# A change to a kernel

A Trainium2 kernel in raw Bass. Each change is traced through the code before it is run; then its result is given, and at the end why.

## The inputs

From the reference program:

~~~python
D_MODEL = 1024
BATCH = 1
SEQ = 256
DEPTH = 2
CHUNK = 64
Q_BLOCK = 128
HEAD_DIM = 64
EPS = 1e-6
ROPE_THETA = 500000.0
ROPE_DIMS = HEAD_DIM // 4
A_HEADS = 4
A_VDIM = 2 * HEAD_DIM
B_HEADS = 8
B_LEFT_CHUNKS = 8
B_BAND = (B_LEFT_CHUNKS + 1) * CHUNK
REL_CLIP = 128
C_HEADS = 8
BRANCH_WIDTH = 512
N_BRANCH = 3
PEER_HEADS = 8
N_KEYS = 128
N_EXPERTS = N_KEYS * N_KEYS
PEER_QDIM = 256
PEER_HALF = PEER_QDIM // 2
PEER_TOPK = 16
PEER_TOKEN_BLOCK = 128
A_QK_W = A_HEADS * 2 * HEAD_DIM
A_V_W = A_HEADS * A_VDIM
B_W = B_HEADS * HEAD_DIM
C_W = C_HEADS * HEAD_DIM
GATE_W = N_BRANCH * D_MODEL
SPLIT_SIZES = (A_QK_W, A_QK_W, A_V_W, B_W, B_W, B_W, C_W, C_W, C_W, GATE_W)
SPLIT_POINTS = tuple(int(v) for v in np.cumsum(SPLIT_SIZES)[:-1])
IN_COLS = sum(SPLIT_SIZES)
kernel_name = 'hybrid_diff_band_stickbreak_peer'
_drawn_inputs = setup_inputs
def setup_inputs(seed: int = 0) -> dict:
    key = jax.random.key(seed)
    ks = jax.random.split(key, 20)
    nrm = lambda k, shape, sc: jax.random.normal(k, shape, jnp.float32) * sc
    gain = lambda k, shape: 1.0 + 0.02 * jax.random.normal(k, shape, jnp.float32)
    return {
        'x': nrm(ks[0], (BATCH, SEQ, D_MODEL), 1.0),
        'norm1_g': gain(ks[1], (DEPTH, D_MODEL)),
        'w_in': nrm(ks[2], (DEPTH, D_MODEL, IN_COLS), D_MODEL ** -0.5),
        'a_qnorm_g': gain(ks[3], (DEPTH, HEAD_DIM)),
        'a_knorm_g': gain(ks[4], (DEPTH, HEAD_DIM)),
        'lam_q1': nrm(ks[5], (DEPTH, HEAD_DIM), 0.1),
        'lam_k1': nrm(ks[6], (DEPTH, HEAD_DIM), 0.1),
        'lam_q2': nrm(ks[7], (DEPTH, HEAD_DIM), 0.1),
        'lam_k2': nrm(ks[8], (DEPTH, HEAD_DIM), 0.1),
        'a_subln_g': gain(ks[9], (DEPTH, A_VDIM)),
        'b_qnorm_g': gain(ks[10], (DEPTH, HEAD_DIM)),
        'b_knorm_g': gain(ks[11], (DEPTH, HEAD_DIM)),
        'b_rel_bias': nrm(ks[12], (DEPTH, B_HEADS, 2 * REL_CLIP + 1), 0.1),
        'w_branch': nrm(ks[13], (DEPTH, N_BRANCH, BRANCH_WIDTH, D_MODEL), BRANCH_WIDTH ** -0.5),
        'w_out': nrm(ks[14], (DEPTH, D_MODEL, D_MODEL), D_MODEL ** -0.5),
        'norm2_g': gain(ks[15], (DEPTH, D_MODEL)),
        'peer_wq': nrm(ks[16], (DEPTH, D_MODEL, PEER_HEADS * PEER_QDIM), D_MODEL ** -0.5),
        'peer_subkeys': nrm(ks[17], (DEPTH, 2, PEER_HEADS, N_KEYS, PEER_HALF), PEER_HALF ** -0.5),
        'peer_u': nrm(ks[18], (DEPTH, N_EXPERTS, D_MODEL), D_MODEL ** -0.5),
        'peer_v': nrm(ks[19], (DEPTH, N_EXPERTS, D_MODEL), PEER_HEADS ** -0.5),
    }
def setup_inputs(seed=0):
    import zlib
    import numpy as np
    out = dict(_drawn_inputs(seed))
    spreads = {}
    factors = {'b_qnorm_g': 4.161, 'b_knorm_g': 4.197}
    for name, (base, spread) in spreads.items():
        noise = np.random.default_rng([zlib.crc32(name.encode()), seed]).standard_normal(out[name].shape)
        drawn = base * np.exp(spread * noise) if base else spread * noise
        out[name] = __import__('jax').numpy.asarray(drawn.astype(out[name].dtype))
    for name, factor in factors.items():
        out[name] = (out[name] * factor).astype(out[name].dtype)
    return out
~~~

## The kernel

This version passes the check below. Parts that the changes do not touch are left out, as marked.

~~~python
import math
from contextlib import ExitStack
import numpy as np
import concourse.bass as bass
from concourse import mybir
D, T, LAYERS = 1024, 256, 2
P = 128
TT = T // P
KC = D // P
HD = 64
A_HEADS, B_HEADS, C_HEADS = 4, 8, 8
PEER_HEADS, KEYS, TOPK = 8, 128, 16
REL = 128
SLOTS, SLOT = 4, 1024
N_QKV, N_GATE, N_BR, N_OUT, N_WQ = 36, 24, 12, 8, 16
N_STREAM = N_QKV + N_GATE + N_BR + N_OUT + N_WQ
PAIRS = KEYS // 2
EARLY = 18
FILL = 32
KEPT = FILL + EARLY
LATE = PAIRS - KEPT
N_EARLY = 2 * EARLY
N_LAYER = N_STREAM + 4 * PAIRS
N_POOL = N_EARLY + 2
N_DVE = N_LAYER - N_POOL
N_FILL = N_STREAM - 2
N_LATE = N_FILL + 2 * FILL
N_V = N_LATE + 4 * LATE
GROUPS = T // 4
ROUNDS = N_LAYER // SLOTS
N_USED = 27 + 12 + 6 + 8
UP_ORDER = (2, 1, 0)
EPS = 1e-6
SCALE = HD ** -0.5
NEG = -1e30
C_N1, C_N2, C_SUB, C_LAMI, C_OML, C_COS, C_SIN = 0, 8, 16, 17, 18, 19, 35
C_GAIN, C_LAM = 51, 307
N_PAR = 563
TOK, VV, QKT, GATE, YT, MRG, BIAS, SCR = 0, 6144, 9216, 15360, 21504, 24576, 26624, 28672
ROPE, LAMW, PAR, MASKS = MRG, MRG + 256, SCR + 3072, SCR + 3072 + 608
SRING, PTR, YSQ, YAN, UPT = 0, 1536, 2560, 3584, 4608
PQT, SSB, CAND, EQ, TOPV, TOPI, TOPF, BV, BEST_D = (
    0, 4096, 9216, 11264, 13312, 13824, 14336, 14848, 16384)
class Signal:
    def __init__(self, sem, per_layer, start=0):
        self.sem, self.per_layer, self.start = sem, per_layer, start
    def at(self, layer, n):
        return layer * self.per_layer + (self.start + n)
class Count:
    def __init__(self):
        self.n = 0
    def one(self, ins):
        self.n += 1
def build(nc, x_in, stream, w_u, w_v, subk, params, bias_in, out):
    F = mybir.dt.float32
    FR = mybir.dt.float32r
    U32 = mybir.dt.uint32
    BF = mybir.dt.bfloat16
    ALU = mybir.AluOpType
    ACT = mybir.ActivationFunctionType
    AX = mybir.AxisListType
    ctx = ExitStack()
    with ctx:
        def sb(name, shape, dt=F):
            return ctx.enter_context(nc.sbuf_tensor(name, shape, dt))
        def sem(name):
            return ctx.enter_context(nc.semaphore(name))
        def overlay(*tensors):
            with ExitStack() as region:
                return [region.enter_context(nc.sbuf_tensor(n, shape, dt)) for n, shape, dt in tensors]
# ... lines 71 to 79 left out
        ya_rs = sb("ya_rs", [P, 2, 4])
        lam = sb("lam", [P, 8])
        gsum = sb("gsum", [P, 8])
        ginv = sb("ginv", [P, 8])
        raw = sb("raw", [P, SLOTS, SLOT])
        w_hi = sb("w_hi", [P, SLOTS, SLOT], FR)
        w_lo = sb("w_lo", [P, SLOTS, SLOT], FR)
        hT_hi = sb("hT_hi", [P, KC, T], FR)
        hT_lo = sb("hT_lo", [P, KC, T], FR)
        hot = overlay(("hot_0", [P, 2, 4, KEYS], F), ("hot_1", [P, 2, 4, KEYS], F))
        wgt_hi, wgt_lo = overlay(("wgt_hi", [P, 2, 512], FR), ("wgt_lo", [P, 2, 512], FR))
        sb("hot_or_wgt", [P, 2 * 2 * 4 * KEYS])
        x = sb("x", [P, TT, D])
        route, = overlay(("route", [P, 3, T], F))
        act_h = sb("act_h", [P, 2, 512])
        _, m_hi, m_lo = overlay(("at_tok", [P, TOK + 8], F), ("m_hi", [P, KC, T], FR), ("m_lo", [P, KC, T], FR))
        _, y_hi, y_lo = overlay(("at_qkt", [P, QKT], F), ("y_hi", [P, 3, 4, T], FR), ("y_lo", [P, 3, 4, T], FR))
        arena = sb("arena", [P, KEYS * T])
        ps = ctx.enter_context(nc.psum_tensor("ps", [P, 8, 512], F))
        def view(off, *shape):
            n = int(np.prod(shape))
            v = arena[:, off:off + n]
            names = "abcd"[:len(shape)]
            if len(shape) == 1:
                return v
            spec = f"p ({' '.join(names)}) -> p {' '.join(names)}"
            return v.rearrange(spec, **dict(zip(names, shape)))
# ... lines 107 to 140 left out
        G = view(0, KEYS, T)
# ... lines 142 to 149 left out
        hi_ready = Signal(sem("hi_ready"), N_LAYER, SLOTS)
        w_ready = Signal(sem("w_ready"), N_DVE, SLOTS)
        early_ready = Signal(sem("early_ready"), N_POOL)
# ... lines 153 to 219 left out
        route_ready = Signal(sem("route_ready"), 2)
        hot_ready = Signal(sem("hot_ready"), GROUPS)
# ... lines 222 to 228 left out
        dve_chain, act_chain, pool_chain = sem("dve_chain"), sem("act_chain"), sem("pool_chain")
        dve_loop = sem("dve_loop")
        seen_sp, seen_dve, seen_pool, seen_pe = sem("seen_sp"), sem("seen_dve"), sem("seen_pool"), sem("seen_pe")
        stored = sem("stored")
        M_CT, M_G0, M_CZ, M_G4, M_ABT, M_G8 = 18, 22, 26, 32, 36, 44
        def proj_bank(m):
            if m >= M_G8:
                return (1, 1, 0, 1)[m - M_G8]
            return m % 8 if m < 18 else (m - 18) % 4
        def gate_m(g):
            return (M_G0, M_G4, M_G8)[g // 4] + g % 4
# ... lines 240 to 254 left out
        SCORE_BANK = (2, 6)
        GATE_STEPS = (0, 1, 2, 3, 7, 8, 11, 12)
        def by_head(i):
            return (i % 8) // 4, i % 4
        def fill_key(pair):
            return KEYS - N_EARLY - 2 * (pair + 1)
        def c_heads(c):
            if c < 2:
                return 1, c, [c + 2 * j for j in range(4)]
            par_, g = (c - 2) % 2, (c - 2) // 2
            return 0, par_, [par_ + 4 * g, par_ + 4 * g + 2]
        block = ctx.enter_context(nc.Block())
        @block.sync
        def _(sp):
            sp.dma_start(x[:], x_in).then_inc(x_loaded, 16)
            def load(layer, n, slot, source, signal=w_ready):
                sp.wait_ge(signal.sem, signal.at(layer, n))
                sp.sem_inc(seen_sp, 1)
                sp.dma_start(raw[:, slot, :], source).then_inc(w_loaded[slot].sem, 16)
            with sp.Fori(0, LAYERS) as layer:
                with sp.Fori(0, N_STREAM // SLOTS) as r:
                    for k in range(SLOTS):
                        load(layer, r * SLOTS + (k + 1 - SLOTS), k,
                             stream[bass.ds(layer * N_STREAM + (r * SLOTS + k), 1), :, :].rearrange(
                                 "a p n -> p (a n)"))
                def load_u(j, n, slot, signal=w_ready):
                    load(layer, n, slot, w_u[bass.ds(layer * KEYS + j, 1), :, :].rearrange("a p n -> p (a n)"), signal)
                def load_v(j, n, slot):
                    load(layer, n, slot, w_v[bass.ds(layer, 1), :, bass.ds(j, 1), :].rearrange(
                        "a p b n -> p (a b n)"))
                for i in range(SLOTS):
                    load_u(KEYS - N_EARLY + i, N_STREAM + i + 1 - SLOTS, i)
                with sp.Fori(1, N_EARLY // SLOTS) as r:
                    for i in range(SLOTS):
                        load_u(r * SLOTS + (KEYS - N_EARLY + i), r * SLOTS + (i + 1 - SLOTS), i, early_ready)
                for n in range(2 * FILL):
                    if n < SLOTS + 2:
                        load_u(fill_key(n // 2) + n % 2, N_EARLY + n + 1 - SLOTS, n % SLOTS, early_ready)
                    else:
                        load_u(fill_key(n // 2) + n % 2, N_FILL + n + 1 - SLOTS, n % SLOTS)
                for i in range(SLOTS):
                    load_u(i, N_LATE + i + 1 - SLOTS, i)
                for e in range(2):
                    load_v(e, N_LATE + 1 + e, e)
                with sp.Fori(1, LATE - 1) as p:
                    for e in range(2):
                        load_u(p * 2 + (2 + e), p * 4 + (N_LATE - 1 + e), 2 + e)
                    for e in range(2):
                        load_v(p * 2 + e, p * 4 + (N_LATE + 1 + e), e)
                for e in range(2):
                    load_v(2 * LATE - 2 + e, N_V - 5 + e, 2 + e)
# ... lines 306 to 312 left out
        def _(pool):
            own = Count()
            def fill(t, value):
                own.one(nc.gpsimd.memset(t, value).then_inc(pool_chain, 1))
            fill(ident[:], 0.0)
            fill(blockmask[:], 0.0)
            fill(half_neg[:], -0.5)
            pool.wait_ge(pool_chain, own.n)
            own.one(nc.gpsimd.affine_select(out=ident[:], in_=ident[:], compare_op=ALU.not_equal, fill=1.0,
                                              base=0, pattern=[[-1, P]], channel_multiplier=1).then_inc(pool_chain, 1))
            own.one(nc.gpsimd.memset(blockmask[0:64, P + 64:2 * P], NEG).then_inc(pool_chain, 1))
            own.one(nc.gpsimd.iota(iota[:], pattern=[[1, P]], base=0, channel_multiplier=0,
                                     allow_small_or_imprecise_dtypes=True).then_inc(pool_chain, 1))
            pool.wait_ge(pool_chain, own.n)
            pool.sem_inc(constants, 1)
            pool.wait_ge(pool_chain, own.n)
            pool.sem_clear(pool_chain)
            own.n = 0
            with pool.Fori(0, LAYERS) as layer:
                pool.wait_ge(layer_done.sem, layer_done.at(layer, 0))
                pool.sem_inc(seen_pool, 1)
                def inverse_root(dst, src, count, wait_for, n, ready):
                    pool.wait_ge(wait_for.sem, wait_for.at(layer, n))
                    pool.sem_inc(seen_pool, 1)
                    own.one(nc.gpsimd.tensor_scalar(dst, src, 1.0 / count, EPS, ALU.mult, ALU.add).then_inc(pool_chain, 1))
                    pool.wait_ge(pool_chain, own.n)
                    nc.gpsimd.tensor_tensor(dst, dst, half_neg[:, 0:dst.shape[-1]], ALU.pow
                                            ).then_inc(ready.sem, 1)
                for t in range(TT):
                    inverse_root(rstd[:, t:t + 1], ssq[:, t:t + 1], D, squared, t + 1, rstd_ready)
                for mask in (ones, strict, below):
                    own.one(nc.gpsimd.memset(mask, 1.0).then_inc(pool_chain, 1))
                pool.wait_ge(pool_chain, own.n)
                own.one(nc.gpsimd.affine_select(out=strict, in_=strict, compare_op=ALU.is_gt, fill=0.0, base=0,
                                                pattern=[[1, P]], channel_multiplier=-1).then_inc(pool_chain, 1))
                nc.gpsimd.affine_select(out=below, in_=below, compare_op=ALU.is_gt, fill=0.0, base=0,
                                        pattern=[[-1, P]], channel_multiplier=1).then_inc(masks_ready.sem, 1)
                pool.wait_ge(bias_loaded.sem, bias_loaded.at(layer, 16))
                pool.sem_inc(seen_pool, 1)
                nc.gpsimd.tensor_tensor(bias[:], bias[:],
                                        blockmask[:].unsqueeze(1).broadcast_to([P, B_HEADS, 2 * P]),
                                        ALU.add).then_inc(bias_ready.sem, 1)
                def mask_keeps():
                    for i in range(2):
                        pool.wait_ge(logs_summed.sem, logs_summed.at(layer, i + 1))
                        pool.sem_inc(seen_pool, 1)
                        if i == 0:
                            pool.wait_ge(masks_ready.sem, masks_ready.at(layer, 1))
                            pool.sem_inc(seen_pool, 1)
                            blocks = ce[:, 0:2, :].rearrange("p a (h q) -> p (a h) q", q=P)
# ... lines 363 to 368 left out
                                                strict.unsqueeze(1).broadcast_to([P, blocks.shape[1], P]), ALU.mult
                                                ).then_inc(keep_ready.sem, 1)
                for i in range(8):
                    inverse_root(qk_rs[:, i, :], qk_ss[:, i, :], HD, ss_ready, i + 1, qkrs_ready)
                mask_keeps()
                for t in range(TT):
                    inverse_root(ya_rs[:, t, :], ya_ss[:, t, :], P, ya_ssr, t + 1, ya_rsr)
                for t in range(TT):
                    inverse_root(rstd[:, t:t + 1], ssq[:, t:t + 1], D, squared, TT + t + 1, rstd_ready)
                with pool.Fori(0, N_EARLY // SLOTS) as r:
                    for i in range(SLOTS):
                        pool.wait_ge(hi_ready.sem, hi_ready.at(layer, r * SLOTS + (N_STREAM + i + 1)))
                        pool.sem_inc(seen_pool, 1)
                        nc.gpsimd.tensor_tensor(w_lo[:, i, :], raw[:, i, :], w_hi[:, i, :].bitcast(F), ALU.subtract
                                                ).then_inc(early_ready.sem, 1)
                for e in range(2):
                    pool.wait_ge(hi_ready.sem, hi_ready.at(layer, N_STREAM + N_EARLY + e + 1))
                    pool.sem_inc(seen_pool, 1)
                    nc.gpsimd.tensor_tensor(w_lo[:, e, :], raw[:, e, :], w_hi[:, e, :].bitcast(F), ALU.subtract
                                            ).then_inc(early_ready.sem, 1)
                pool.wait_ge(pool_chain, own.n)
                pool.sem_clear(pool_chain)
                own.n = 0
        @block.tensor
        def _(pe):
            mm = nc.tensor.matmul
            for s in (h_mm, v_mm, g_mm):
                pe.sem_inc(s.sem, s.start)
            def product(out_, left, right, start, stop, group=False):
                mm(out_, left[0], right[0], start=start, stop=False, skip_group_check=group)
                mm(out_, left[0], right[1], start=False, stop=False, skip_group_check=group)
                return mm(out_, left[1], right[0], start=False, stop=stop, skip_group_check=group)
            pe.wait_ge(constants, 1)
            def transposes(dst, src, count):
                for q in range(count):
                    last = nc.tensor.transpose(dst[:, q * P:(q + 1) * P], src[:, q * P:(q + 1) * P], ident[:])
                return last
            with pe.Fori(0, LAYERS) as layer:
                def norm_transposes(which):
                    for n in range(4):
                        t, half = n // 2, n % 2
                        if half == 0:
                            pe.wait_ge(xs_ready.sem, xs_ready.at(layer, 2 * which + t + 1))
                        transposes(ps[:, n, :], xs[:, t, half * 512:(half + 1) * 512], 4
                                   ).then_inc(normT_mm.sem, 1)
                def by_token(lhs, bank, n0, signal, first_wait, lhs_wait=lambda k: None):
                    for k in range(4):
                        pe.wait_ge(w_ready.sem, w_ready.at(layer, n0 + k + 1))
                        lhs_wait(k)
                        for t in range(TT):
# ... lines 419 to 429 left out
                def by_feature(bank, n0, signal, parts=(0, 1)):
                    for c2 in parts:
                        pe.wait_ge(w_ready.sem, w_ready.at(layer, n0 + c2 + 1))
                        for kc in range(KC):
                            last = product(ps[:, bank, c2 * T:(c2 + 1) * T],
                                           [w[:, (n0 + c2) % SLOTS, kc * P:(kc + 1) * P] for w in (w_hi, w_lo)],
                                           [h[:, kc, :] for h in (hT_hi, hT_lo)], start=(kc == 0), stop=(kc == KC - 1))
                        last.then_inc((w_used if c2 == 0 else signal).sem, 1)
# ... lines 438 to 440 left out
                    def bank_free(t):
                        if 2 * cb + t >= 8:
                            pe.wait_ge(proj_ev.sem, proj_ev.at(layer, 2 * cb + t - 7))
                    by_token((hT_hi, hT_lo), lambda t: proj_bank(2 * cb + t), 4 * cb, proj_mm, bank_free)
                def feature_tile(m, ten, t):
                    transposes(ps[:, proj_bank(m), :], tok[:, ten, t, :], 4).then_inc(proj_mm.sem, 1)
# ... lines 447 to 449 left out
                def gate_tiles(g0):
                    for g in range(g0, g0 + 4):
                        pe.wait_ge(proj_ev.sem, proj_ev.at(layer, gate_m(g) - 3))
                        by_feature(proj_bank(gate_m(g)), N_QKV + 2 * g, proj_mm)
# ... lines 454 to 493 left out
                def score(i):
                    t, ch = by_head(i)
                    q_, k_ = (0, 1) if i < 8 else (2, 3)
                    for c in range(2):
                        rows = slice(64 * c, 64 * c + 64)
                        last = mm(ps[:, SCORE_BANK[i % 2] + c, 0:(t + 1) * P],
                                  qkT[rows, q_, ch, t * P:(t + 1) * P], qkT[rows, k_, ch, 0:(t + 1) * P],
                                  start=True, stop=True)
                    last.then_inc(score_mm.sem, 1)
                def prob_transposes(i):
                    t, _ = by_head(i)
                    pe.wait_ge(prob_ready.sem, prob_ready.at(layer, i + 1))
                    if i >= 2:
                        pe.wait_ge(probT_ready.sem, probT_ready.at(layer, i - 1))
                    elif i == 0:
                        pe.wait_ge(yc_ready.sem, yc_ready.at(layer, 2))
                    for c in range(1 if i < 8 else 2):
                        last = transposes(ps[:, 4 + i % 2, c * (t + 1) * P:(c + 1) * (t + 1) * P],
                                          sring[:, i % 3, c, :], t + 1)
                    last.then_inc(probT_mm.sem, 1)
# ... lines 514 to 569 left out
                for c in range(2):
                    by_token((m_hi, m_lo), lambda t: 4 + 2 * c + t, N_STREAM - N_WQ - N_OUT + 4 * c, wout_mm,
                             lambda t: None,
                             lambda k: pe.wait_ge(merged_ready.sem, merged_ready.at(layer, k + 1)) if c == 0 else None)
                norm_transposes(1)
                pe.wait_ge(hT_ready.sem, hT_ready.at(layer, 8))
# ... lines 576 to 589 left out
                with pe.Fori(0, EARLY // 2) as r:
                    for k in range(2):
                        pe.wait_ge(early_gelu.sem, early_gelu.at(layer, r * 2 + (k - 1)))
                        for e in range(2):
                            pe.wait_ge(early_ready.sem, early_ready.at(layer, r * SLOTS + (2 * k + e + 1)))
                            for kc in range(KC):
                                last = product(ps[:, 2 + k, e * T:(e + 1) * T],
# ... lines 597 to 599 left out
                        last.then_inc(early_mm.sem, 1)
                def route_transposes(t):
                    pe.wait_ge(rt_ready.sem, rt_ready.at(layer, t + 1))
                    transposes(ps[:, t, :], rt_tok[:, t, :, :].rearrange("p a b -> p (a b)"), 3
                               ).then_inc(rtT_mm.sem, 1)
                def gate_group(n, k):
                    pe.wait_ge(hot_weighted.sem, hot_weighted.at(layer, n + 1))
                    pe.wait_ge(g_ready.sem, g_ready.at(layer, n - 1))
                    for q in range(4):
                        last = mm(ps[:, k, q * P:(q + 1) * P], hot[k][:, 0, q, :], hot[k][:, 1, q, :],
                                  start=True, stop=True)
                    last.then_inc(g_mm.sem, 1)
                def fill_slot(u, k, e, first=False):
                    if first:
                        pe.wait_ge(early_ready.sem, early_ready.at(layer, N_EARLY + e + 1))
                    else:
                        pe.wait_ge(w_ready.sem, w_ready.at(layer, u * 2 + (N_FILL + e + 1)))
                    for kc in range(KC):
                        last = product(ps[:, 2 + k, e * T:(e + 1) * T],
                                       [w[:, 2 * k + e, kc * P:(kc + 1) * P] for w in (w_hi, w_lo)],
                                       [h[:, kc, :] for h in (hT_hi, hT_lo)], start=(kc == 0), stop=(kc == KC - 1))
                    last.then_inc(fill_mm.sem, 1)
                def fill_pair(u, k):
                    pe.wait_ge(fill_used.sem, fill_used.at(layer, u - 1))
                    for e in range(2):
                        fill_slot(u, k, e)
                        gate_group(u * 2 + e, e)
                route_transposes(0)
                pe.wait_ge(early_gelu.sem, early_gelu.at(layer, EARLY - 1))
                fill_slot(0, 0, 0, first=True)
                route_transposes(1)
                gate_group(0, 0)
                fill_slot(0, 0, 1, first=True)
                gate_group(1, 1)
                pe.wait_ge(early_gelu.sem, early_gelu.at(layer, EARLY))
                pe.sem_inc(seen_pe, 1)
                with pe.Fori(0, FILL // 2 - 1) as it:
                    fill_pair(it * 2 + 1, 1)
                    fill_pair(it * 2 + 2, 0)
                fill_pair(FILL - 1, 1)
                def hidden(p, k, slot, n):
                    pe.wait_ge(gelu_ready.sem, gelu_ready.at(layer, p - 1))
                    for e in range(2):
                        pe.wait_ge(w_ready.sem, w_ready.at(layer, n + (e + 1)))
                        for kc in range(KC):
                            last = product(ps[:, k, e * T:(e + 1) * T],
                                           [w[:, slot + e, kc * P:(kc + 1) * P] for w in (w_hi, w_lo)],
                                           [h[:, kc, :] for h in (hT_hi, hT_lo)], start=(kc == 0), stop=(kc == KC - 1))
                    last.then_inc(h_mm.sem, 1)
                def expert_out(p, k, slot, n, first=False, final=False):
                    pe.wait_ge(wgt_ready.sem, wgt_ready.at(layer, p + 1))
                    for e in range(2):
                        pe.wait_ge(w_ready.sem, w_ready.at(layer, n + (e + 1)))
                        for t in range(TT):
                            for half in range(2):
                                last = product(ps[:, 4 + 2 * t + half, :],
                                               [w[:, k, e * T + t * P:e * T + (t + 1) * P] for w in (wgt_hi, wgt_lo)],
                                               [w[:, slot + e, half * 512:(half + 1) * 512] for w in (w_hi, w_lo)],
                                               start=(first and e == 0), stop=(final and e == 1),
                                               group=True)
                    last.then_inc(v_mm.sem, 1)
                def u_and_v(p, k, first=False):
                    hidden(p + 1, 1 - k, 2, p * 4 + (N_LATE + 2))
                    expert_out(p, k, 0, p * 4 + (N_LATE + 4), first)
# ... lines 664 to 676 left out
        def _(act):
# ... lines 678 to 683 left out
            with act.Fori(0, LAYERS) as layer:
                def load_small():
                    act.wait_ge(wgt_ready.sem, wgt_ready.at(layer, 0))
                    act.dma_start(par[:], params[bass.ds(layer, 1), :, :].rearrange("a p n -> p (a n)")
                                  ).then_inc(par_loaded.sem, 16)
                    act.dma_start(bias[:].rearrange("p a b -> p (a b)"),
                                  bias_in[bass.ds(layer, 1), :, :].rearrange("a p n -> p (a n)")
                                  ).then_inc(bias_loaded.sem, 16)
                def split(n):
                    if n < SLOTS:
                        act.wait_ge(v_mm.sem, v_mm.at(layer, n // 2 - 1))
                    else:
                        sig, count = used(n - SLOTS)
                        act.wait_ge(sig.sem, sig.at(layer, count))
                    w = w_loaded[n % SLOTS]
                    act.wait_ge(w.sem, w.at(layer, 16 * (n // SLOTS + 1)))
                    f(w_hi[:, n % SLOTS, :], raw[:, n % SLOTS, :], ACT.Copy).then_inc(hi_ready.sem, 1)
                def square_sums(done, n):
                    for t in range(TT):
                        act.wait_ge(done.sem, done.at(layer, n + t))
                        f(nsq[:, t, :], x[:, t, :], ACT.Square, accum_out=ssq[:, t:t + 1]
                          ).then_inc(squared.sem, 1)
                def norm_rows(which):
                    for t in range(TT):
                        act.wait_ge(rstd_ready.sem, rstd_ready.at(layer, 2 * which + t + 1))
                        f(xs[:, t, :], x[:, t, :], ACT.Copy, scale=rstd[:, t:t + 1]).then_inc(xs_ready.sem, 1)
                    for n in range(4):
                        t, half = n // 2, n % 2
                        act.wait_ge(gained.sem, gained.at(layer, 4 * which + n + 1))
                        f(hT_hi[:, 4 * half:4 * half + 4, t * P:(t + 1) * P],
                          htmp[:, n, :].rearrange("p (a b) -> p a b", a=4), ACT.Copy).then_inc(hT_hi_ready.sem, 1)
# ... lines 715 to 734 left out
                def take_feature_tile(m, ten, t):
                    act.wait_ge(proj_mm.sem, proj_mm.at(layer, m + 1))
                    f(qkT[:, ten, :, t * P:(t + 1) * P], ps[:, proj_bank(m), :].rearrange("p (a b) -> p a b", a=4),
                      ACT.Copy).then_inc(proj_ev.sem, 1)
                def take_gate(g):
                    act.wait_ge(proj_mm.sem, proj_mm.at(layer, gate_m(g) + 1))
                    f(gates[:, 2 * g:2 * g + 2, :], ps[:, proj_bank(gate_m(g)), :].rearrange(
                        "p (a b) -> p a b", a=2), ACT.Copy).then_inc(proj_ev.sem, 1)
                def take_gates(g0):
                    for g in range(g0, g0 + 4):
                        for k in range(2):
                            split(N_QKV + 2 * g + k + SLOTS)
                        take_gate(g)
# ... lines 748 to 780 left out
                def take_probT(i):
                    t, _ = by_head(i)
                    n = (1 if i < 8 else 2) * (t + 1) * P
                    act.wait_ge(probT_mm.sem, probT_mm.at(layer, i + 1))
                    if i >= 2:
                        act.wait_ge(mix_mm.sem, mix_mm.at(layer, i - 1))
                    f(ptr[:, i % 2, 0:n], ps[:, 4 + i % 2, 0:n], ACT.Copy).then_inc(probT_ready.sem, 1)
                def take_yb(t):
                    act.wait_ge(mix_mm.sem, mix_mm.at(layer, 12 + 4 * t))
                    f(yT[:, 1, :, t * P:(t + 1) * P], ps[:, t, :].rearrange("p (a b) -> p a b", a=4), ACT.Copy
                      ).then_inc(yb_ready.sem, 1)
# ... lines 792 to 823 left out
                def split_e(slot, rnd, sig, count):
                    act.wait_ge(sig.sem, sig.at(layer, count))
                    act.wait_ge(w_loaded[slot].sem, w_loaded[slot].at(layer, rnd * 16 + 16))
                    f(w_hi[:, slot, :], raw[:, slot, :], ACT.Copy).then_inc(hi_ready.sem, 1)
                for n in range(N_WQ // 2):
# ... lines 829 to 835 left out
                    f(pqT[:, 2 * n:2 * n + 2, :], ps[:, 4 + n % 4, :].rearrange("p (a b) -> p a b", a=2),
                      ACT.Copy).then_inc(pq_ready.sem, 1)
                for n in range(8):
                    act.wait_ge(s_mm.sem, s_mm.at(layer, n + 1))
                    f(scores[:, n // 4, (n % 4) * 4:(n % 4) * 4 + 4, :],
                      ps[:, n, :].rearrange("p (a b) -> p a b", a=4), ACT.Copy).then_inc(s_ready.sem, 1)
                def early_pair(q, k, rnd, first=False, between=()):
                    for e in range(2):
                        sig, count = used(N_STREAM - 2 + e) if first else (early_mm, q)
                        split_e(2 * (1 - k) + e, rnd, sig, count)
                    for t in between:
                        exponents(t)
                    act.wait_ge(early_mm.sem, early_mm.at(layer, q + 1))
                    at = KEYS - N_EARLY
                    f(G[:, at:at + 2, :] if first else G[:, bass.ds(q * 2 + at, 2), :],
                      ps[:, 2 + k, :].rearrange("p (a b) -> p a b", a=2), ACT.Gelu).then_inc(early_gelu.sem, 1)
                def early_pairs(q0, count):
                    with act.Fori(0, count // 2) as r:
                        for k in range(2):
                            early_pair(r * 2 + (q0 + k), 1 - k, r + (N_STREAM // SLOTS + (q0 + k + 1) // 2))
                def exponents(t):
                    act.wait_ge(best_ready.sem, best_ready.at(layer, t + 1))
                    f(bd[:, t, :], bd[:, t, :], ACT.Exp).then_inc(best_exp.sem, 1)
# ... lines 859 to 862 left out
                def fill_split(n, sig, count):
                    split_e(n % SLOTS, (N_STREAM + N_EARLY + n) // SLOTS, sig, count)
                for e in range(2):
                    fill_split(e, early_mm, EARLY - 1)
                act.wait_ge(early_mm.sem, early_mm.at(layer, EARLY))
                f(G[:, KEYS - 2:KEYS, :], ps[:, 3, :].rearrange("p (a b) -> p a b", a=2), ACT.Gelu
                  ).then_inc(early_gelu.sem, 1)
                for e in range(2):
                    fill_split(2 + e, early_mm, EARLY)
                for t in range(TT):
                    act.wait_ge(rtT_mm.sem, rtT_mm.at(layer, t + 1))
                    f(route[:, :, t * P:(t + 1) * P], ps[:, t, 0:3 * P].rearrange("p (a b) -> p a b", a=3),
                      ACT.Copy).then_inc(route_ready.sem, 1)
                act.wait_ge(route_ready.sem, route_ready.at(layer, 2))
                def weigh_hot(n):
                    act.wait_ge(hot_ready.sem, hot_ready.at(layer, n + 1))
                    for q in range(4):
                        row = hot[n % 2][:, 0, q, :]
                        last = f(row, row, ACT.Copy, scale=route[:, 2, 4 * n + q:4 * n + q + 1])
                    last.then_inc(hot_weighted.sem, 1)
                def take_group(n):
                    act.wait_ge(kept_done.sem, kept_done.at(layer, n + 1))
                    top = fill_key(n // 2 - 1)
                    f(G[:, 0:top, 4 * n:4 * n + 4],
                      ps[:, n % 2, :].rearrange("p (t j) -> p j t", t=4)[:, 0:top, :], ACT.Copy
                      ).then_inc(g_ready.sem, 1)
                for n in range(2):
                    weigh_hot(n)
# ... lines 891 to 906 left out
                FIRST = (N_STREAM + N_EARLY + 2 * FILL) // SLOTS
                def experts(p, k, first=False):
                    rnd = p + FIRST
                    if not first:
                        for e in range(2):
                            split_e(2 + e, rnd, h_mm, p + 1)
                    act.wait_ge(h_mm.sem, h_mm.at(layer, p + 1))
                    act.wait_ge(wgt_ready.sem, wgt_ready.at(layer, p - 1))
                    f(act_h[:, k, :], ps[:, k, :], ACT.Gelu).then_inc(gelu_ready.sem, 1)
                    for e in range(2):
                        sig, count = (h_mm, 1) if first else (v_mm, p)
                        split_e(e, rnd + 1, sig, count)
# ... lines 919 to 934 left out
        def _(dve):
# ... lines 936 to 941 left out
            with dve.Fori(0, LAYERS) as layer:
                def split(n):
                    for i in n:
                        dve.wait_ge(hi_ready.sem, hi_ready.at(layer, i + 1))
                        v.tensor_tensor(w_lo[:, i % SLOTS, :], raw[:, i % SLOTS, :],
                                        w_hi[:, i % SLOTS, :].bitcast(F), ALU.subtract).then_inc(w_ready.sem, 1)
# ... lines 948 to 979 left out
                def head_sums(i):
                    dve.wait_ge(sq_ready.sem, sq_ready.at(layer, i + 1))
                    v.tensor_reduce(qk_ss[:, i, :], sq[:, i, :].rearrange("p (h d) -> p h d", h=8), AX.X, ALU.add
                                    ).then_inc(ss_ready.sem, 1)
# ... lines 984 to 1080 left out
                def ya_sums(t):
                    dve.wait_ge(ya_sq.sem, ya_sq.at(layer, t + 1))
                    v.tensor_reduce(ya_ss[:, t, :], ysq[:, t, :].rearrange("p (h d) -> p h d", h=4), AX.X, ALU.add
                                    ).then_inc(ya_ssr.sem, 1)
                def ya_norm(t):
                    dve.wait_ge(ya_rsr.sem, ya_rsr.at(layer, t + 1))
                    v.tensor_tensor(yan[:, t, :].rearrange("p (h d) -> p h d", h=4),
                                    ps[:, t, :].rearrange("p (h d) -> p h d", h=4),
                                    ya_rs[:, t, :].unsqueeze(2).broadcast_to([P, 4, P]), ALU.mult
                                    ).then_inc(ya_normed.sem, 1)
# ... lines 1091 to 1102 left out
                def split_outputs(b, done):
                    dve.wait_ge(done.sem, done.at(layer, 2))
                    own.one(v.tensor_copy(y_hi[:, b, :, :], yT[:, b, :, :]).then_inc(dve_chain, 1))
                    dve.wait_ge(dve_chain, own.n)
                    v.tensor_tensor(y_lo[:, b, :, :], yT[:, b, :, :], y_hi[:, b, :, :].bitcast(F), ALU.subtract
                                    ).then_inc(y_split.sem, 1)
# ... lines 1109 to 1137 left out
                def add_out(n):
                    c, t = n // 2, n % 2
                    dve.wait_ge(wout_mm.sem, wout_mm.at(layer, n + 1))
                    v.tensor_tensor(x[:, t, c * 512:(c + 1) * 512], x[:, t, c * 512:(c + 1) * 512],
                                    ps[:, 4 + n, :], ALU.add).then_inc(x_mid.sem, 1)
# ... lines 1143 to 1184 left out
                def places(t):
# ... lines 1186 to 1194 left out
                    for s in range(2):
                        own.one(v.tensor_tensor(chosen, pabf[:, s].unsqueeze(3).broadcast_to([P, 8, 16, 16]),
                                                iota[:, 0:16].unsqueeze(1).unsqueeze(1).broadcast_to([P, 8, 16, 16]),
                                                ALU.is_equal).then_inc(dve_chain, 1))
                        dve.wait_ge(dve_chain, own.n)
                        own.one(v.tensor_tensor(eq[:], chosen,
                                                keys[:, :, s, :].unsqueeze(2).broadcast_to([P, 8, 16, 16]),
                                                ALU.mult).then_inc(dve_chain, 1))
                        dve.wait_ge(dve_chain, own.n)
                        own.one(v.tensor_reduce(rt_tok[:, t, s, :].rearrange("p (h k) -> p h k", h=8), eq[:], AX.X,
                                                ALU.add).then_inc(dve_chain, 1))
                def weights(t):
                    dve.wait_ge(best_exp.sem, best_exp.at(layer, t + 1))
                    if t:
                        dve.wait_ge(rt_ready.sem, rt_ready.at(layer, t))
                    own.one(v.tensor_reduce(gsum[:], bd[:, t, :].rearrange("p (h k) -> p h k", h=8), AX.X, ALU.add).then_inc(dve_chain, 1))
                    dve.wait_ge(dve_chain, own.n)
                    own.one(v.reciprocal(ginv[:], gsum[:]).then_inc(dve_chain, 1))
                    dve.wait_ge(dve_chain, own.n)
                    v.tensor_tensor(rt_tok[:, t, 2, :].rearrange("p (h k) -> p h k", h=8),
                                    bd[:, t, :].rearrange("p (h k) -> p h k", h=8),
                                    ginv[:].unsqueeze(2).broadcast_to([P, 8, 16]), ALU.mult
                                    ).then_inc(rt_ready.sem, 1)
# ... lines 1218 to 1222 left out
                weights(1)
                def split_e(n, slot):
                    dve.wait_ge(hi_ready.sem, hi_ready.at(layer, n + (N_POOL + 1)))
                    v.tensor_tensor(w_lo[:, slot, :], raw[:, slot, :], w_hi[:, slot, :].bitcast(F), ALU.subtract
                                    ).then_inc(w_ready.sem, 1)
                def make_hot(n):
                    tokens = slice(4 * n, 4 * n + 4)
                    v.tensor_tensor(hot[n % 2][:], iota[:].unsqueeze(1).unsqueeze(1).broadcast_to([P, 2, 4, KEYS]),
                                    route[:, 0:2, tokens].unsqueeze(3).broadcast_to([P, 2, 4, KEYS]),
                                    ALU.is_equal).then_inc(hot_ready.sem, 1)
                def keep(n):
                    dve.wait_ge(g_mm.sem, g_mm.at(layer, n + 1))
                    top = fill_key(n // 2 - 1)
                    kept = G[:, top:KEYS, 4 * n:4 * n + 4]
                    v.tensor_tensor(kept, kept, ps[:, n % 2, :].rearrange("p (t j) -> p j t", t=4)[:, top:KEYS, :],
                                    ALU.mult).then_inc(kept_done.sem, 1)
                def weigh_fill(u):
                    built = 8 * (u + 1)
                    dve.wait_ge(g_ready.sem, g_ready.at(layer, 2 * u + 2))
                    dve.wait_ge(fill_gelu.sem, fill_gelu.at(layer, u + 1))
                    pair = G[:, fill_key(u):fill_key(u) + 2, 0:built]
                    v.tensor_tensor(pair, pair, ps[:, 2 + u % 2, :].rearrange("p (a b) -> p a b", a=2)[:, :, 0:built],
                                    ALU.mult).then_inc(fill_used.sem, 1)
                split_e(N_FILL + 2, 2)
                dve.wait_ge(route_ready.sem, route_ready.at(layer, 2))
                dve.sem_inc(seen_dve, 1)
                for n in range(2):
                    make_hot(n)
                dve.wait_ge(early_gelu.sem, early_gelu.at(layer, EARLY))
                for u in range(FILL):
                    last_pair = u == FILL - 1
                    keep(2 * u)
                    if not last_pair:
                        make_hot(2 * u + 2)
                    split_e(N_FILL + 2 * u + 3, (2 * u + 3) % SLOTS)
                    keep(2 * u + 1)
                    if not last_pair:
                        make_hot(2 * u + 3)
                    weigh_fill(u)
                    if not last_pair:
                        split_e(N_FILL + 2 * u + 4, (2 * u + 4) % SLOTS)
                def weigh(p, k, at):
                    dve.wait_ge(gelu_ready.sem, gelu_ready.at(layer, p + 1))
                    a = act_h[:, k, :].rearrange("p (a b) -> p a b", a=2)
                    v.tensor_tensor(a, a, G[:, at, :], ALU.mult).then_inc(dve_loop, 1)
                    dve.wait_ge(dve_loop, 1)
                    dve.sem_inc(seen_dve, 1)
                    dve.wait_ge(v_mm.sem, v_mm.at(layer, p - 1))
                    v.tensor_copy(wgt_hi[:, k, :], act_h[:, k, :]).then_inc(dve_loop, 1)
                    dve.wait_ge(dve_loop, 2)
                    dve.sem_clear(dve_loop)
                    v.tensor_tensor(wgt_lo[:, k, :], act_h[:, k, :], wgt_hi[:, k, :].bitcast(F), ALU.subtract
                                    ).then_inc(wgt_ready.sem, 1)
                def experts(p, k, at):
                    for e in range(2):
                        split_e(p * 4 + (N_LATE + 2 + e), 2 + e)
                    weigh(p, k, at)
                    for e in range(2):
                        split_e(p * 4 + (N_LATE + 4 + e), e)
# ... lines 1282 to 1288 left out
                dve.wait_ge(kept_done.sem, kept_done.at(layer, GROUPS))
                dve.wait_ge(fill_used.sem, fill_used.at(layer, FILL))
                dve.sem_inc(seen_dve, 1)
                with dve.Fori(0, KEPT // 2) as it:
# ... lines 1293 to 1311 left out
def kernel(x, norm1_g, w_in, a_qnorm_g, a_knorm_g, lam_q1, lam_k1, lam_q2, lam_k2, a_subln_g, b_qnorm_g,
# ... lines 1313 to 1315 left out
    L = LAYERS
    f32 = np.float32
    def arr(a):
        return np.asarray(a)
    def chunk_pairs(w, blocks):
        return w.reshape(L, 4, 2, P, blocks, 512).transpose(0, 4, 1, 3, 2, 5).reshape(L, 4 * blocks, P, SLOT)
    def columns(w):
        n = w.shape[-1] // P
        return w.reshape(L, KC, P, n, P).transpose(0, 3, 2, 1, 4).reshape(L, n, P, SLOT)
# ... lines 1325 to 1335 left out
    def everywhere(a):
        return np.broadcast_to(a[:, None, :], (L, P, a.shape[-1]))
# ... lines 1338 to 1341 left out
    def table(a):
        return np.broadcast_to(a.astype(f32).reshape(TT, P, 8).transpose(1, 0, 2).reshape(1, P, 16), (L, P, 16))
# ... lines 1344 to 1359 left out
    args = [nc.dram_tensor(k, a.shape, mybir.dt.from_np(a.dtype), kind="ExternalInput").ap()
            for k, a in arrays.items()]
    out = nc.dram_tensor("out_0", (P, TT, D), mybir.dt.float32, kind="ExternalOutput").ap()
# ... lines 1363 to 1366 left out
~~~

## The check

Each version is built for the chip and then run in the instruction-level simulator with its race detector on. The run must end, and the outputs must be finite and agree with the reference within bounds. A version can fail by a data race, a semaphore race, a deadlock, NaN or inf, wrong values, a read of memory that it has not written, or a refusal by the build. The simulator fills memory that was never written with NaN and refuses most reads of bytes that still belong to an earlier tile.

## Change 1, to the kernel above

~~~diff
--- before.py
+++ after.py
@@ -21,10 +21,9 @@
 LATE = PAIRS - KEPT
 N_EARLY = 2 * EARLY
 N_LAYER = N_STREAM + 4 * PAIRS
-N_POOL = N_EARLY + 2
+N_POOL = N_EARLY + 2 * FILL
 N_DVE = N_LAYER - N_POOL
-N_FILL = N_STREAM - 2
-N_LATE = N_FILL + 2 * FILL
+N_LATE = N_STREAM
 N_V = N_LATE + 4 * LATE
 GROUPS = T // 4
 ROUNDS = N_LAYER // SLOTS
@@ -86,11 +85,12 @@
         w_lo = sb("w_lo", [P, SLOTS, SLOT], FR)
         hT_hi = sb("hT_hi", [P, KC, T], FR)
         hT_lo = sb("hT_lo", [P, KC, T], FR)
-        hot = overlay(("hot_0", [P, 2, 4, KEYS], F), ("hot_1", [P, 2, 4, KEYS], F))
+        hot = overlay(("hot_0", [P, 2, 4, KEYS], FR), ("hot_1", [P, 2, 4, KEYS], FR))
         wgt_hi, wgt_lo = overlay(("wgt_hi", [P, 2, 512], FR), ("wgt_lo", [P, 2, 512], FR))
         sb("hot_or_wgt", [P, 2 * 2 * 4 * KEYS])
+        hot_lo = sb("hot_lo", [P, 2, 4, KEYS], FR)
         x = sb("x", [P, TT, D])
-        route, = overlay(("route", [P, 3, T], F))
+        route, route_w = overlay(("route", [P, 2, T], F), ("route_w", [P, 2, T], FR))
         act_h = sb("act_h", [P, 2, 512])
         _, m_hi, m_lo = overlay(("at_tok", [P, TOK + 8], F), ("m_hi", [P, KC, T], FR), ("m_lo", [P, KC, T], FR))
         _, y_hi, y_lo = overlay(("at_qkt", [P, QKT], F), ("y_hi", [P, 3, 4, T], FR), ("y_lo", [P, 3, 4, T], FR))
@@ -288,12 +288,9 @@
                     for i in range(SLOTS):
                         load_u(r * SLOTS + (KEYS - N_EARLY + i), r * SLOTS + (i + 1 - SLOTS), i, early_ready)
                 for n in range(2 * FILL):
-                    if n < SLOTS + 2:
-                        load_u(fill_key(n // 2) + n % 2, N_EARLY + n + 1 - SLOTS, n % SLOTS, early_ready)
-                    else:
-                        load_u(fill_key(n // 2) + n % 2, N_FILL + n + 1 - SLOTS, n % SLOTS)
+                    load_u(fill_key(n // 2) + n % 2, N_EARLY + n + 1 - SLOTS, n % SLOTS, early_ready)
                 for i in range(SLOTS):
-                    load_u(i, N_LATE + i + 1 - SLOTS, i)
+                    load_u(i, N_POOL + i + 1 - SLOTS, i, early_ready)
                 for e in range(2):
                     load_v(e, N_LATE + 1 + e, e)
                 with sp.Fori(1, LATE - 1) as p:
@@ -375,17 +372,12 @@
                     inverse_root(ya_rs[:, t, :], ya_ss[:, t, :], P, ya_ssr, t + 1, ya_rsr)
                 for t in range(TT):
                     inverse_root(rstd[:, t:t + 1], ssq[:, t:t + 1], D, squared, TT + t + 1, rstd_ready)
-                with pool.Fori(0, N_EARLY // SLOTS) as r:
+                with pool.Fori(0, N_POOL // SLOTS) as r:
                     for i in range(SLOTS):
                         pool.wait_ge(hi_ready.sem, hi_ready.at(layer, r * SLOTS + (N_STREAM + i + 1)))
                         pool.sem_inc(seen_pool, 1)
                         nc.gpsimd.tensor_tensor(w_lo[:, i, :], raw[:, i, :], w_hi[:, i, :].bitcast(F), ALU.subtract
                                                 ).then_inc(early_ready.sem, 1)
-                for e in range(2):
-                    pool.wait_ge(hi_ready.sem, hi_ready.at(layer, N_STREAM + N_EARLY + e + 1))
-                    pool.sem_inc(seen_pool, 1)
-                    nc.gpsimd.tensor_tensor(w_lo[:, e, :], raw[:, e, :], w_hi[:, e, :].bitcast(F), ALU.subtract
-                                            ).then_inc(early_ready.sem, 1)
                 pool.wait_ge(pool_chain, own.n)
                 pool.sem_clear(pool_chain)
                 own.n = 0
@@ -606,14 +598,13 @@
                     pe.wait_ge(hot_weighted.sem, hot_weighted.at(layer, n + 1))
                     pe.wait_ge(g_ready.sem, g_ready.at(layer, n - 1))
                     for q in range(4):
-                        last = mm(ps[:, k, q * P:(q + 1) * P], hot[k][:, 0, q, :], hot[k][:, 1, q, :],
-                                  start=True, stop=True)
+                        mm(ps[:, k, q * P:(q + 1) * P], hot[k][:, 0, q, :], hot[k][:, 1, q, :],
+                           start=True, stop=False)
+                        last = mm(ps[:, k, q * P:(q + 1) * P], hot_lo[:, k, q, :], hot[k][:, 1, q, :],
+                                  start=False, stop=True)
                     last.then_inc(g_mm.sem, 1)
-                def fill_slot(u, k, e, first=False):
-                    if first:
-                        pe.wait_ge(early_ready.sem, early_ready.at(layer, N_EARLY + e + 1))
-                    else:
-                        pe.wait_ge(w_ready.sem, w_ready.at(layer, u * 2 + (N_FILL + e + 1)))
+                def fill_slot(u, k, e):
+                    pe.wait_ge(early_ready.sem, early_ready.at(layer, u * 2 + (N_EARLY + e + 1)))
                     for kc in range(KC):
                         last = product(ps[:, 2 + k, e * T:(e + 1) * T],
                                        [w[:, 2 * k + e, kc * P:(kc + 1) * P] for w in (w_hi, w_lo)],
@@ -626,10 +617,10 @@
                         gate_group(u * 2 + e, e)
                 route_transposes(0)
                 pe.wait_ge(early_gelu.sem, early_gelu.at(layer, EARLY - 1))
-                fill_slot(0, 0, 0, first=True)
+                fill_slot(0, 0, 0)
                 route_transposes(1)
                 gate_group(0, 0)
-                fill_slot(0, 0, 1, first=True)
+                fill_slot(0, 0, 1)
                 gate_group(1, 1)
                 pe.wait_ge(early_gelu.sem, early_gelu.at(layer, EARLY))
                 pe.sem_inc(seen_pe, 1)
@@ -871,14 +862,14 @@
                     fill_split(2 + e, early_mm, EARLY)
                 for t in range(TT):
                     act.wait_ge(rtT_mm.sem, rtT_mm.at(layer, t + 1))
-                    f(route[:, :, t * P:(t + 1) * P], ps[:, t, 0:3 * P].rearrange("p (a b) -> p a b", a=3),
-                      ACT.Copy).then_inc(route_ready.sem, 1)
+                    f(route[:, :, t * P:(t + 1) * P], ps[:, t, 0:2 * P].rearrange("p (a b) -> p a b", a=2), ACT.Copy)
+                    f(route_w[:, 0, t * P:(t + 1) * P], ps[:, t, 2 * P:3 * P], ACT.Copy).then_inc(route_ready.sem, 1)
                 act.wait_ge(route_ready.sem, route_ready.at(layer, 2))
                 def weigh_hot(n):
                     act.wait_ge(hot_ready.sem, hot_ready.at(layer, n + 1))
                     for q in range(4):
                         row = hot[n % 2][:, 0, q, :]
-                        last = f(row, row, ACT.Copy, scale=route[:, 2, 4 * n + q:4 * n + q + 1])
+                        last = f(row, row.bitcast(F), ACT.Copy, scale=route_w[:, 0, 4 * n + q:4 * n + q + 1].bitcast(F))
                     last.then_inc(hot_weighted.sem, 1)
                 def take_group(n):
                     act.wait_ge(kept_done.sem, kept_done.at(layer, n + 1))
@@ -1229,7 +1220,12 @@
                     tokens = slice(4 * n, 4 * n + 4)
                     v.tensor_tensor(hot[n % 2][:], iota[:].unsqueeze(1).unsqueeze(1).broadcast_to([P, 2, 4, KEYS]),
                                     route[:, 0:2, tokens].unsqueeze(3).broadcast_to([P, 2, 4, KEYS]),
-                                    ALU.is_equal).then_inc(hot_ready.sem, 1)
+                                    ALU.is_equal).then_inc(dve_chain, 1)
+                    own.n += 1
+                    dve.wait_ge(dve_chain, own.n)
+                    v.tensor_tensor(hot_lo[:, n % 2], hot[n % 2][:, 0].bitcast(F),
+                                    route_w[:, 1, tokens].bitcast(F).unsqueeze(2).broadcast_to([P, 4, KEYS]),
+                                    ALU.mult).then_inc(hot_ready.sem, 1)
                 def keep(n):
                     dve.wait_ge(g_mm.sem, g_mm.at(layer, n + 1))
                     top = fill_key(n // 2 - 1)
@@ -1243,9 +1239,11 @@
                     pair = G[:, fill_key(u):fill_key(u) + 2, 0:built]
                     v.tensor_tensor(pair, pair, ps[:, 2 + u % 2, :].rearrange("p (a b) -> p a b", a=2)[:, :, 0:built],
                                     ALU.mult).then_inc(fill_used.sem, 1)
-                split_e(N_FILL + 2, 2)
-                dve.wait_ge(route_ready.sem, route_ready.at(layer, 2))
-                dve.sem_inc(seen_dve, 1)
+                for t in range(TT):
+                    dve.wait_ge(route_ready.sem, route_ready.at(layer, t + 1))
+                    own.one(v.tensor_tensor(route_w[:, 1, t * P:(t + 1) * P], ps[:, t, 2 * P:3 * P],
+                                            route_w[:, 0, t * P:(t + 1) * P].bitcast(F), ALU.subtract).then_inc(dve_chain, 1))
+                dve.wait_ge(dve_chain, own.n)
                 for n in range(2):
                     make_hot(n)
                 dve.wait_ge(early_gelu.sem, early_gelu.at(layer, EARLY))
@@ -1254,13 +1252,10 @@
                     keep(2 * u)
                     if not last_pair:
                         make_hot(2 * u + 2)
-                    split_e(N_FILL + 2 * u + 3, (2 * u + 3) % SLOTS)
                     keep(2 * u + 1)
                     if not last_pair:
                         make_hot(2 * u + 3)
                     weigh_fill(u)
-                    if not last_pair:
-                        split_e(N_FILL + 2 * u + 4, (2 * u + 4) % SLOTS)
                 def weigh(p, k, at):
                     dve.wait_ge(gelu_ready.sem, gelu_ready.at(layer, p + 1))
                     a = act_h[:, k, :].rearrange("p (a b) -> p a b", a=2)
~~~

### Trace

1. The hunks in order.
- Constants: N_POOL 38→100, N_FILL removed, N_LATE 158→96. N_DVE and N_V follow.
- Memory: `hot` becomes FR, `hot_lo` is new, `route` shrinks to two rows, and `route_w` (FR, two rows) is new.
- SP: all fill loads and the first four late loads wait on `early_ready`.
- Pool: the w_lo loop runs N_POOL//SLOTS trips and the two-slot tail goes.
- PE: `gate_group` issues two FR matmuls per q, and `fill_slot` waits on `early_ready`.
- ACT: two copies per route tile; `weigh_hot` uses bitcasts.
- DVE: `make_hot` gains a second instruction, the residual `route_w[:, 1]` is added, and the fill `split_e` calls and a `seen_dve` go.

2. Counts. N_STREAM = 36+24+12+8+16 = 96, N_EARLY = 36, FILL = 32, LATE = 14, N_LAYER = 96+256 = 352. The new N_POOL = 36+64 = 100, N_DVE = 252, N_LATE = 96, N_V = 152. Does DVE really make 252 increments per layer? Stream 96, late 4·14 = 56, and the V tiles of 50 kept pairs 100: total 252. The old 314 was 62 more, the fill slots 2 to 63. Layer 1 offsets of `w_ready` therefore hold. Pool: 25 trips × 4 = 100 increments of `early_ready`, matching its per-layer count.

3. Hi indices. DVE `split_e` waits `n + (N_POOL + 1)`: for n = 96 that is 197. The first late tile has hi index 96+100 = 196, so its completion is count 197. The old code gave 158+38+1 = 197 as well. Pool trip r = 9, i = 0 waits 36+96+1 = 133, fill 0; r = 24, i = 3 waits 196, fill 63. Both match. Lines 891-906 and 1282-1288, which hold further splits, are left out; their printed neighbours index through these constants.

4. Raw reuse. Fill n = 0 loads slot 0 after `early_ready` 36+0+1-4 = 33, early tile 32, also slot 0. Fill 6 waits 39, fill 2, slot 2. Fill 63 waits 96, fill 59, slot 3. Late i = 0 waits 100+1-4 = 97, fill 60, slot 0. Then `load_v(0)` waits `w_ready` 97, late tile 0 by DVE. Each wait names the last reader of that slot, and Pool's subtract follows ACT's split through `hi_ready`.

5. Could Pool overwrite a w_lo slot that PE still reads? Pool waits `hi_ready`, which ACT raises after waiting for PE (`early_mm` for the first four fill slots). For fill 0 that is `early_mm` 17, the pair that last used slots 0 and 1. Later fill splits are in left-out lines, but their ACT waits also protect w_hi and are not altered by who subtracts. The handover fill 60 (Pool) to late 0 (DVE) on slot 0 passes through `early_ready` to PE, then PE's completion to ACT, then `hi_ready`.

6. PE's waits. `early_ready.at(layer, u * 2 + (N_EARLY + e + 1))`: u = 0 gives 37, 38; u = 16 gives 69, 70; u = 31 gives 99, 100. Pool produces exactly 100, so the last wait is met.

7. Deadlock? ACT does fill splits 0 to 3 before the route copies. PE does `route_transposes(0)`, `fill_slot(0,0,0)` on count 37, `route_transposes(1)`, then `gate_group(0,0)` on `hot_weighted` 1. That needs DVE's `make_hot(0)`, which needs both route tiles, whose transposes precede `gate_group(0,0)` on PE. Pool waits on nothing but `hi_ready` there. DVE lost waits and gained only its own chain. No cycle appears.

8. Overlay sizes. `route` is 2·256·4 = 2048 bytes, `route_w` 2048, total 4096. `act_h`, which lies over them, is 2·512·4 = 4096. The pair fits exactly, without touching the arena. `hot_0` and `hot_1` still fill 8192 of `hot_or_wgt`.

9. Space. `hot_lo` adds 2·4·128·4 = 4096 bytes. Printed tensors: arena 131072, three rings 49152, hT 16384, x 8192, hot 8192, act_h 4096: 217088, plus small ones, partly in left-out lines 71 to 79. The Trainium skill gives 224 KiB = 229376 bytes active and about 208 KiB after a descriptor scratch; the old printed total already exceeds 212992, so that full scratch cannot be reserved here. With the addition the sum is 221184, leaving at most 8192, less the scratch that is reserved, for tensors mostly of a kilobyte or less (ident 512, blockmask 1024, iota 512). The total cannot be completed; it probably fits.

10. Who writes `route_w` before it is read? ACT writes row 0 from `ps[:, t, 2 * P:3 * P]`, with `route_ready` on that second copy. The first copy, to `route`, has no increment; ScalarE is a strict FIFO per the Trainium skill, and `weigh_hot` equally signals four activations by its last. DVE then writes row 1 for columns 0-127 and 128-255 and waits `dve_chain` for both before `make_hot(0)`. All bytes are covered.

11. PSUM banks. Could DVE's new read of bank t meet ACT or PE? DVE reads bank 0 after `route_ready` 1, when ACT has finished bank 0; ACT may then read bank 1, another bank. Bank 1 is read after count 2. PE's next writes to banks 0 and 1 are `gate_group(0,0)` and `(1,1)`, behind `hot_weighted`, behind `hot_ready`, behind the `dve_chain` wait covering both reads. Fill matmuls use banks 2 and 3. The subtract has one PSUM input and one SBUF input, which VectorE allows.

12. `make_hot`. The first instruction increments `dve_chain`, `own.n += 1`, and the wait stands before the second, which reads `hot[:, 0]`: the same-engine read-after-write that the Trainium skill warns of is covered. `hot_ready` is on the second, so ACT's in-place scaling cannot precede it. Shapes: [P,4,128] against `route_w[:, 1, tokens]` [P,4] unsqueezed to [P,4,128]. Does `dve_chain` get cleared under these counts? The text from `weights(1)` to the end of the fill loop is printed without a clear; the clear is in later left-out lines and would use `own.n`.

13. `hot_lo` reuse: `make_hot(2)` follows `keep(0)`, which waits `g_mm` 1, so PE is finished with half 0. `make_hot(63)` follows `keep(61)`, `g_mm` 62, half 1. `act_h` is overwritten by the late Gelu only after ACT's last `weigh_hot`, behind the last `hot_ready`.

14. Values. Row 0 is the FR rounding of the weight, row 1 the FR rounding of the remainder. hot row = one-hot × hi, `hot_lo` = one-hot × lo, and the second operand is 0 or 1. The sum restores nearly the fp32 weight. `start=True, stop=False` then `start=False, stop=True` close each q before the next q's start clears bits of the bank; per the Trainium skill only bits are cleared, not data. All operands of these matmuls are FR, written under FR names by DVE or ACT.

15. The removed `seen_dve`: each `route_ready` wait now stands before a real DVE instruction, as in `split_outputs`. No consumer of that count is printed, and the wait itself remains.

16. Weighing: no printed fault remains. The riskiest new access is DVE's read of PSUM banks 0 and 1 for `route_w[:, 1]`; it is closed by `dve.wait_ge(dve_chain, own.n)` ahead of `make_hot`. The remaining doubt is the space total and left-out lines. The forecast is a pass.

Verdict before the run: it passes the check (chance of passing: 84 in 100).

### Result

The version deadlocked.

~~~text
DeadlockException: Deadlock detected!
simulate(): machine quiescent with 31 timeline(s) still parked — deadlock:
  core 0 I-100: parked on SemWait { wait: SyncWait { sync_type: semaphore, id: 106, ant_name: Some("w_ready"), wait_mode: sem_ge_reg, wait_value: None, wait_reg: Some("SP_tmp_97") }, receive_overhead_ns: 0 }
  core 0 I-1192: parked on SemWait { wait: SyncWait { sync_type: semaphore, id: 121, ant_name: Some("layer_done"), wait_mode: sem_ge_reg, wait_value: None, wait_reg: Some("Pool_tmp_1189") }, receive_overhead_ns: 8 }
  core 0 I-5118: parked on SemWait { wait: SyncWait { sync_type: semaphore, id: 106, ant_name: Some("w_ready"), wait_mode: sem_ge_reg, wait_value: None, wait_reg: Some("PE_tmp_5115") }, receive_overhead_ns: 29 }
  core 0 I-5188: parked on SemWait { wait: SyncWait { sync_type: semaphore, id: 183, ant_name: Some("v_mm"), wait_mode: sem_ge_reg, wait_value: None, wait_reg: Some("Activation_tmp_5162") }, receive_overhead_ns: 4 }
  core 
~~~

## Trying a fix

The cut message shows PE and SP on `w_ready`, ACT on `v_mm` and Pool on `layer_done`; it prints no counts. In the old DVE fill loop, `split_e(N_FILL + 2 * u + 4, ...)` at u = 30 was index 94 + 64 = 158 = old `N_LATE`, and `split_e(N_FILL + 2 * u + 3, ...)` at u = 31 was 159. Those were late tiles 0 and 1, not fills. Deleting both lines loses them, while `experts` starts at `N_LATE + 2`. DVE likely makes 250 increments against `N_DVE` = 252, with later ones standing in too early for missing tiles. A repair must split tiles 96 and 97 into slots 0 and 1 before tile 98. Pool cannot take them: `early_ready` is sized to 100 and PE's `hidden` waits on `w_ready`. Directly after the fill loop keeps DVE's order.

~~~diff
--- before.py
+++ after.py
@@ -1257,4 +1257,6 @@
                         make_hot(2 * u + 3)
                     weigh_fill(u)
+                for e in range(2):
+                    split_e(N_LATE + e, e)
                 def weigh(p, k, at):
                     dve.wait_ge(gelu_ready.sem, gelu_ready.at(layer, p + 1))
~~~

The two calls wait `hi_ready` 197 and 198 and raise `w_ready` to 97 and 98, which `load_v` and PE's first `hidden` wait for; the layer total becomes 252. No DVE fill work needs these tiles, so standing after the loop adds no cycle in printed code. No memory is added. The risks are ACT's left-out splits of late tiles, and a race or value fault in the new `hot_lo` and `route_w` path that the deadlock hid. A pass is likely. Chance of passing: 87 in 100.

The patched version passed the check.

The run confirms the two added calls and, with them, the rest of change 1 as one version; it was not run on a chip. The patch cures the fault and adds no wait beyond those of the calls. "keeps DVE's order" holds only among the splits: the old loop made late tile 0 before `keep(62)` and tile 1 before `keep(63)`. That 250 increments were made rests on left-out lines.

## Why change 1 failed

What decides the case is the code's counting rule: `at` counts on from a fixed per-layer total, and a wait does not know which tile raised the semaphore, so a missing call is made up by the next one until the calls run out. Before the change, DVE's 64 calls in and ahead of the fill loop, indices 96 to 159, covered 62 fill tiles and both late ones.

The shortage of two can therefore travel towards the tail, where the waits for the last tiles stay unmet; the loops there are in left-out lines, and which trip parked is not shown. On a chip the same waits could never be met, so it should hang (not run); before that, `hidden(0)` could read `w_lo` left from fill 60 and 61.

The trace in hindsight. Step 2 went wrong. "Does DVE really make 252 increments per layer?" was answered by adding up tiles that need a split, not calls that make one. It noted "The old 314 was 62 more" but never set 62 against the 64 calls deleted, whose last two, in trips u = 30 and u = 31, lie past fill 63. Its "Layer 1 offsets of `w_ready` therefore hold" was false with it.

Step 3 tested "for n = 96 that is 197", a call that no printed line still makes, while `experts` starts at 98. Steps 4 and 5 repeat the assumption with "late tile 0 by DVE" and "late 0 (DVE)". Step 1's "the fill `split_e` calls" hid the two late ones. Step 7's "DVE lost waits" overlooked the lost increments, so "No cycle appears" left an unmeetable wait untested. Step 16's "no printed fault remains" was false for the same reason: the deleted calls stand in the diff. The space doubt in step 9 is settled by the patched version, which keeps `hot_lo` and passes.

To carry over. When a change moves a range of work to another engine and deletes the old calls, count the deleted calls and their first and last indices against the new owner's range. A per-layer constant states what is needed; only the remaining calls show what is delivered.
